# A change to a kernel

A Trainium2 kernel in raw Bass. Each change is traced through the code before it is run; then its result is given, and at the end why.

## The inputs

From the reference program:

~~~python
D_MODEL = 1024
BATCH = 1
SEQ = 256
DEPTH = 1
DEC_BATCH = 1
DEC_SEQ = 1024
PAST_LEN = 256
GRID_W = 64
EPS = 1e-6
D_HY = 512
HY_SHORT = 3
N_BANDS = 8
FILT_EMB = 1 + 2 * N_BANDS
FILT_HID = 64
DECAY_SLOW = -math.log(1e-2) / 1.5
DECAY_FAST = -math.log(1e-2) / 0.3
D_FN = 512
N_FN_GROUPS = 4
FN_GROUP = D_FN // N_FN_GROUPS
D_RG = 1024
N_RG_BLOCKS = 8
RG_BLOCK = D_RG // N_RG_BLOCKS
RG_CONV = 4
RG_C = 8.0
D_FF = -(-8 * D_MODEL // (3 * 256)) * 256
D_IN = 3 * D_HY + D_FN + 2 * D_RG + 3 * D_MODEL
SPLITS = (3 * D_HY, 3 * D_HY + D_FN, 3 * D_HY + D_FN + D_RG, 3 * D_HY + D_FN + 2 * D_RG)
kernel_name = 'hybrid_hyena_fnet_rglru_prefix_step'
_drawn_inputs = setup_inputs
def setup_inputs(seed: int = 0) -> dict:
    key = jax.random.key(seed)
    ks = iter(jax.random.split(key, 48))
    def nrm(shape, scale):
        return jax.random.normal(next(ks), shape, jnp.float32) * scale
    D = D_MODEL
    lam_u = jax.random.uniform(next(ks), (DEPTH, 2, D_RG), jnp.float32, 0.9, 0.999)
    return {
        'x_prompt': nrm((BATCH, SEQ, D), 1.0),
        'x_sample': nrm((DEC_BATCH, DEC_SEQ, D), 1.0),
        'c': nrm((DEC_BATCH, D), 1.0),
        'state_rglru': nrm((DEC_BATCH, DEPTH, 2, D_RG), 0.5),
        'c_ctx': nrm((D,), 1.0),
        'norm1_g': 1.0 + nrm((DEPTH, D), 0.02),
        'norm2_g': 1.0 + nrm((DEPTH, D), 0.02),
        'w_ada': nrm((DEPTH, D, 6 * D), 0.5 * D ** -0.5),
        'b_ada': nrm((DEPTH, 6 * D), 0.01),
        'w_in': nrm((DEPTH, D, D_IN), D ** -0.5),
        'hy_conv_w': nrm((DEPTH, HY_SHORT, 3 * D_HY), HY_SHORT ** -0.5),
        'hy_conv_b': nrm((DEPTH, 3 * D_HY), 0.01),
        'hy_f_w1': nrm((DEPTH, FILT_EMB, FILT_HID), FILT_EMB ** -0.5),
        'hy_f_b1': nrm((DEPTH, FILT_HID), 0.1),
        'hy_f_w2': nrm((DEPTH, FILT_HID, FILT_HID), FILT_HID ** -0.5),
        'hy_f_b2': nrm((DEPTH, FILT_HID), 0.1),
        'hy_f_w3': nrm((DEPTH, FILT_HID, 4 * D_HY), FILT_HID ** -0.5),
        'hy_f_freq': 1.0 + nrm((DEPTH, FILT_HID), 0.1),
        'hy_bias': nrm((DEPTH, 2, D_HY), 0.1),
        'w_a': nrm((DEPTH, D_HY, D), D_HY ** -0.5),
        'w_b': nrm((DEPTH, D_FN, D), D_FN ** -0.5),
        'rg_conv_w': nrm((DEPTH, RG_CONV, D_RG), RG_CONV ** -0.5),
        'rg_conv_b': nrm((DEPTH, D_RG), 0.01),
        'rg_wr': nrm((DEPTH, 2, N_RG_BLOCKS, RG_BLOCK, RG_BLOCK), RG_BLOCK ** -0.5),
        'rg_br': nrm((DEPTH, 2, D_RG), 0.01),
        'rg_wi': nrm((DEPTH, 2, N_RG_BLOCKS, RG_BLOCK, RG_BLOCK), RG_BLOCK ** -0.5),
        'rg_bi': nrm((DEPTH, 2, D_RG), 0.01),
        'rg_lam': jnp.log(lam_u) - jnp.log1p(-lam_u),
        'w_c': nrm((DEPTH, D_RG, D), D_RG ** -0.5),
        'w_o': nrm((DEPTH, D, D), D ** -0.5),
        'w_gu': nrm((DEPTH, D, 2 * D_FF), D ** -0.5),
        'w_down': nrm((DEPTH, D_FF, D), D_FF ** -0.5),
        'final_g': 1.0 + nrm((D,), 0.02),
    }
def setup_inputs(seed=0):
    import zlib
    import numpy as np
    out = dict(_drawn_inputs(seed))
    spreads = {}
    factors = {'state_rglru': 8.0,
     'norm1_g': 3.687,
     'norm2_g': 8.0,
     'rg_br': 29.325,
     'rg_bi': 26.166,
     'final_g': 7.554,
     'rg_conv_b': 6.258}
    for name, (base, spread) in spreads.items():
        noise = np.random.default_rng([zlib.crc32(name.encode()), seed]).standard_normal(out[name].shape)
        drawn = base * np.exp(spread * noise) if base else spread * noise
        out[name] = __import__('jax').numpy.asarray(drawn.astype(out[name].dtype))
    for name, factor in factors.items():
        out[name] = (out[name] * factor).astype(out[name].dtype)
    return out
~~~

## The kernel

This version passes the check below. Parts that the changes do not touch are left out, as marked.

~~~python
import math
from contextlib import ExitStack
import numpy as np
import concourse.bass as bass
from concourse import mybir
F32 = mybir.dt.float32
F32R = mybir.dt.float32r
ALU = mybir.AluOpType
ACT = mybir.ActivationFunctionType
AX_X = mybir.AxisListType.X
P = 128
D = 1024
KD = D // P
LAT, CTX = 1024, 256
T = LAT + CTX
NL, NC = LAT // P, CTX // P
NT = NL + NC
PIECES = [(0, 512, 0), (512, 1024, 0), (1024, 1280, 1)]
SEQS = [(0, LAT, 0), (LAT, T, 1)]
D_HY = 512
CH = D_HY // P
# ... lines 22 to 25 left out
FILT_EMB, FILT_HID = 17, 64
FH = 9 + 3
PAD_LAT, PAD_CTX, PAD_T = 2, 2 + LAT + 2, 2 + LAT + 2 + CTX + 2
HALF_GROUPS = 24
ADA_FIRST = 8
ROWS_FIRST = ADA_FIRST // 2
QUAD, QUADS = 32, 4
# ... lines 33 to 38 stand in the diff
V_HY = V_BADA + 48
V_LAM = V_HY + 64
V_HB = V_LAM + 2 * KD
V_SEL = V_HB + 8
V_ALL = V_SEL + 2
R_CONV, R_CONVB, R_BR, R_BI, R_ST = 512, 516, 517, 519, 521
# ... lines 45 to 130 left out
    sums = []
# ... lines 132 to 167 left out
    def add(self, ins):
        ins.then_inc(self.sem, 1)
        self.n += 1
    def settle(self):
        if self.n:
            self.eng.wait_ge(self.sem, self.n)
# ... lines 174 to 181 left out
    def add(self, out, a, b):
        self.chain.loose(self.dve.tensor_tensor(out, a, b, ALU.add))
# ... lines 184 to 191 left out
class MixUnits:
    def __init__(self, base, units):
        self.base, self.units = list(base), units
    def uses(self, b):
        return len([j for j in range(self.units) if j % MIX_BANKS == b])
    def bank(self, j):
        return j % MIX_BANKS
    def nth(self, it, j):
        b = j % MIX_BANKS
        return it * self.uses(b) + (self.base[b] + j // MIX_BANKS)
    def after(self, passes):
        return [self.base[b] + passes * self.uses(b) for b in range(MIX_BANKS)]
def places(buf, width, first=0):
    def at(a, b=None, step=1):
# ... lines 206 to 211 left out
def spectrum_places(buf):
    def at(name):
# ... lines 214 to 218 left out
def inverse_places(buf):
    def at(name, a=None, b=None):
        part = 0 if "re" in name else 1
# ... lines 222 to 233 left out
BLOCKS = [((0, 2, 4, 6), slice(0, 8, 2)), ((8, 9, 10, 11), slice(8, 12)), ((1, 3, 5, 7), slice(1, 8, 2))]
def build_program(nc, dr):
    ctx = ExitStack()
    with ctx:
        def sem(name):
            return ctx.enter_context(nc.semaphore(name))
        def sb(stack, name, shape, dt=F32):
            return stack.enter_context(nc.sbuf_tensor(name, shape, dt))
        w_raw = [sb(ctx, f"w_raw{s}", [P, D]) for s in range(2)]
        w_hi = [sb(ctx, f"w_hi{s}", [P, D], F32R) for s in range(2)]
        w_lo = [sb(ctx, f"w_lo{s}", [P, D], F32R) for s in range(2)]
# ... lines 245 to 252 stand in the diff
        vec = sb(ctx, "vec", [P, V_ALL])
        mod = sb(ctx, "mod", [P, 48, 2])
        norm_a = sb(ctx, "norm_a", [P, KD, 2])
        fin = sb(ctx, "fin", [P, KD, 2])
        ones = sb(ctx, "ones", [P, P])
        eps = sb(ctx, "eps", [P, 1])
# ... lines 259 to 262 left out
        sp_w = sb(ctx, "sp_w", [P, 6, 2 * KD])
        sp_pos = sb(ctx, "sp_pos", [P, 2 * KD])
        sp_neg = sb(ctx, "sp_neg", [P, 2 * KD])
        cvec = sb(ctx, "cvec", [P, KD, 2])
        csilu = sb(ctx, "csilu", [P, KD, QUAD])
        banks = ctx.enter_context(nc.psum_tensor("ps", [P, 8 * 512], F32))
        ps = [banks[:, 512 * b:512 * b + 512] for b in range(8)]
# ... lines 270 to 276 stand in the diff
        ada_w += ada_early
        st = ExitStack()
        x_in = sb(st, "x_in", [P, KD, T])
        x_sq_sum = sb(st, "x_sq_sum", [P, T])
        x_sq = [sb(st, f"x_sq{s}", [P, T]) for s in range(2)]
        rstd_ctx = x_sq[1][:, LAT:T]
        f_bias = sb(st, "f_bias", [P, 2])
        u_t = [sb(st, f"u_t{s}", [P, 512]) for s in range(2)]
        rstd_col = sb(st, "rstd_col", [P, 2 * NT])
# ... lines 286 to 292 stand in the diff
        decay = sb(st, "decay", [P, NT, P])
        w3 = sb(st, "w3", [P, 2 * P])
        taps = sb(st, "taps", [P, NT, 2, P])
        tsum = sb(st, "tsum", [P, NT, P])
# ... lines 297 to 300 left out
        taps_sq_b = kstage[:, 0:2 * NT, :]
        st.close()
        st = ExitStack()
# ... lines 304 to 313 left out
        st = ExitStack()
# ... lines 315 to 322 left out
        st = ExitStack()
# ... lines 324 to 341 left out
        st = ExitStack()
# ... lines 343 to 362 left out
        st = ExitStack()
# ... lines 364 to 367 left out
        st = ExitStack()
# ... lines 369 to 382 left out
        x_loaded = [sem(f"x_loaded{k}") for k in range(KD)]
# ... lines 384 to 396 left out
        proj_done = [sem(f"proj_done{b}") for b in range(3)]
        proj_free = [sem(f"proj_free{b}") for b in range(3)]
        mix_done = [sem(f"mix_done{b}") for b in range(MIX_BANKS)]
        mix_free = [sem(f"mix_free{b}") for b in range(MIX_BANKS)]
# ... lines 401 to 404 left out
        consts_set = sem("consts_set")
        csilu_set = sem("csilu_set")
        arg_ready = sem("arg_ready")
        sin_ready = sem("sin_ready")
        ada_row_ready = sem("ada_row_ready")
        mod_ready = sem("mod_ready")
        sp_ready = sem("sp_ready")
        sp_e, sp_l = sem("sp_e"), sem("sp_l")
        sq_ready = sem("sq_ready")
        x_sq_summed = sem("x_sq_summed")
        rms_ready, diag_ready, norm_ready = sem("rms_ready"), sem("diag_ready"), sem("norm_ready")
# ... lines 416 to 439 left out
        f_done = [sem(f"f_done{b}") for b in range(8)]
        f_free = [sem(f"f_free{b}") for b in range(8)]
        ahi_ready, act_ready = sem("ahi_ready"), sem("act_ready")
        sq3_ready, sq3_summed = sem("sq3_ready"), sem("sq3_summed")
# ... lines 444 to 454 stand in the diff
        u2 = MixUnits(u1_last.after(1), 12 + 5 + 3 + 12)
        RG_UNIT, FN1_UNIT, FN2_UNIT = (0, 12 + 5 + 3), 12, 12 + 5
        u3 = MixUnits(u2.after(KD // 2), 2 * (3 + 6 + 5))
        out_base = u3.after(CH)
        NORM_BANKS = (1, 2, 3)
        LAST = FFN_STEPS - 1
        END_SUM = (ps[3][:, 0:8], ps[5][:, 0:8], ps[0][:, 0:4])
        END_RSTD = (ps[4][:, 0:512], ps[5][:, 0:512], ps[0][:, 0:256])
# ... lines 463 to 465 left out
        def mix(b):
            return ps[FIRST_MIX + b]
        Z_ORDER = [2, 3, 0, 1] + list(range(4, 16))
# ... lines 469 to 486 left out
        def _(sp):
# ... lines 488 to 492 left out
            sp.dma_start(feats[:], dr["feats"]).then_inc(filt1_in, 16)
            sp.dma_start(f_w1[:], dr["f_w1"]).then_inc(filt1_in, 16)
            sp.dma_start(f_vec[:], dr["f_vec"]).then_inc(filt_in, 16)
            sp.dma_start(f_w2[:], dr["f_w2"]).then_inc(filt_in, 16)
            sp.dma_start(vec[:], dr["vec"]).then_inc(vec_in, 16)
            sp.dma_start(x_in[:, 0, :], dr["x"][0]).then_inc(x_loaded[0], 16)
            sp.dma_start(cvec[:], dr["cvec"]).then_inc(cvec_in, 16)
            for k in range(1, KD):
                sp.dma_start(x_in[:, k, :], dr["x"][k]).then_inc(x_loaded[k], 16)
# ... lines 502 to 507 left out
            sp.wait_ge(ada_row_ready, 1)
            for g in range(2):
                sp.dma_start(ada_w[g][:], dr["w_ada"][ADA_FIRST + g]).then_inc(ada_in[g], 16)
            for stored in (k_stored, za_stored, zb_stored, zc_stored, gate_stored, hy_stored[0], hy_stored[1]):
                sp.sem_inc(stored, 16)
            sp.wait_ge(h_ready, 3 * KD)
            def load_taps(i):
                sp.dma_start(w3[:], dr["w3"][i]).then_inc(w3_in, 16)
                sp.dma_start(decay[:], dr["decay"][i]).then_inc(decay_in, 16)
            def l1_pass(i, last):
# ... lines 518 to 524 left out
                if not last:
                    sp.wait_ge(ada_row_ready, i + (ROWS_FIRST + 1))
# ... lines 527 to 649 left out
        def _(pool):
# ... lines 651 to 653 left out
            nc.gpsimd.memset(zero_col[:], 0.0).then_inc(consts_set, 1)
            for ready in [hy_conved, xr_ready, zc_ready, z_ready] + f_free:
                pool.sem_inc(ready, 1)
            pool.wait_ge(consts_set, 3)
# ... lines 658 to 666 left out
            with pool.Fori(1, OUT_TILE0 // 2 + 1) as m:
                for s in range(2):
                    pool.wait_ge(proj_done[2], 2 * m + s)
# ... lines 670 to 690 left out
        def _(pe):
            mm = nc.tensor.matmul
# ... lines 693 to 696 left out
            def projection(use, ws, xs, cols, made=None, pieces=(0, 1, 2)):
                for b in pieces:
                    a, e, _ = PIECES[b]
                    pe.wait_ge(proj_free[b], use)
# ... lines 701 to 705 left out
                    ins.then_inc(proj_done[b], 1)
# ... lines 707 to 711 left out
            def mix_unit(units, it, j):
                b = units.bank(j)
                pe.wait_ge(mix_free[b], units.nth(it, j))
                return mix(b), mix_done[b]
            def ada_row_unit(units, it, j, slots, loads):
                out, done = mix_unit(units, it, j)
                for n, slot in enumerate(slots):
                    pe.wait_ge(ada_in[slot], loads)
                    for k in range(KD):
                        g = k % QUADS
                        ins = mm(out[QUAD * g:QUAD * g + QUAD, n * 256:(n + 1) * 256], csilu[:, k, :],
                                 ada_w[slot][:, k * 256:(k + 1) * 256], start=k < QUADS, stop=k >= KD - QUADS)
                ins.then_inc(done, 1)
            def ada_turn_unit(units, it, j, rows, at, width):
                out, done = mix_unit(units, it, j)
                pe.wait_ge(ada_row_ready, rows)
                for q in range(width // P):
# ... lines 729 to 762 stand in the diff
                    o = out[:, s * P:(s + 1) * P]
                    re, im = a_buf[:, q, :], a_buf[:, IMAG_AT[q], :] if HAS_IMAG[q] else None
                    terms = [(0, re), (1, im)] if not imag else [(2, re), (0, im)]
                    terms = [x for x in terms if x[1] is not None]
                    for n, (m, part) in enumerate(terms):
                        ins = mm(o, mats[:, q, m, :], part, start=n == 0, stop=n == len(terms) - 1)
                ins.then_inc(done, 1)
            pe.wait_ge(consts_in, 16)
            def taps_units(units, it, j0, loads):
                pe.wait_ge(w3_in, loads)
                for group in ((0, 1), (2, 3), (4,)):
                    banks_of = [mix_unit(units, it, j0 + j) for j in group]
# ... lines 775 to 783 stand in the diff
            def l1_pass(i, units, it, last):
                ada_row_unit(units, it, 0, range(2), 16 * i + 32)
                pe.wait_ge(fa_ready, 2 * i + 1)
                for j in range(3):
                    fwd_unit(units, it, 1 + j, range(4 * j, 4 * j + 4), False, f_a, fwd)
                projection_tile(2 * i + 1, 1)
                out, done = mix_unit(units, it, 4)
                pe.wait_ge(ss_ready, i + 1)
                for seq in range(2):
                    ins = mm(out[:, 2 * seq:2 * seq + 2], ss_k[:, seq, :], ones[:, 0:2], start=True, stop=True)
                ins.then_inc(done, 1)
# ... lines 795 to 806 left out
            def fnet_channels(c):
                pe.wait_ge(fn_const_in, 32)
                pe.wait_ge(fna_ready, c + 1)
                for j in range(5):
                    out, done = mix_unit(u2, c, FN1_UNIT + j)
# ... lines 812 to 824 left out
                    ins.then_inc(done, 1)
            def fnet_tokens(c):
                for j in range(5):
                    pe.wait_ge(mix_free[u2.bank(FN1_UNIT + j)], u2.nth(c, FN1_UNIT + j) + 1)
                for j in range(3):
                    out, done = mix_unit(u2, c, FN2_UNIT + j)
# ... lines 831 to 834 left out
                    ins.then_inc(done, 1)
            with pe.Fori(0, KD // 2) as m:
                for s in range(2):
# ... lines 838 to 844 left out
                    for j in range(12):
                        out, done = mix_unit(u2, m, RG_UNIT[s] + j)
                        a, e, _ = PIECES[j % 3]
                        mm(out[:, 0:e - a], rpack[s][:, (j // 3) * P:(j // 3 + 1) * P], xr[:, a:e],
                           start=True, stop=True).then_inc(done, 1)
# ... lines 850 to 1033 left out
        def _(act):
            own = Chain(act, act_step)
            fn = nc.scalar.activation
            def take_mix(units, it, j):
                b = units.bank(j)
                act.wait_ge(mix_done[b], units.nth(it, j) + 1)
                return mix(b), mix_free[b]
            def mix_taken(units, it, j):
                act.wait_ge(mix_free[units.bank(j)], units.nth(it, j) + 1)
            def take_proj(use, b):
                act.wait_ge(proj_done[b], use + 1)
                return ps[b], proj_free[b]
# ... lines 1046 to 1059 stand in the diff
                    act.wait_ge(x_sq_summed, k - 2)
# ... lines 1061 to 1098 stand in the diff
                    n = KD * p + k
                    if U_BY_ACT[n]:
                        if n >= 2:
                            act.wait_ge(h_ready, n - 1)
                        fn(u_t[n % 2][:, 0:e - a], x_in[:, k, a:e], ACT.Identity, bias=mod[:, k, seq:seq + 1],
                           scale=norm_a[:, k, seq:seq + 1]).then_inc(u_act, 1)
                    if p < 2:
                        fn(h_hi[:, k, a:e], x_in[:, k, a:e], ACT.Identity, bias=mod[:, k, seq:seq + 1],
                           scale=norm_a[:, k, seq:seq + 1]).then_inc(hi_ready, 1)
                    else:
                        act.wait_ge(u_ready, u_made(n, False))
                        fn(h_hi[:, k, a:e], u_t[n % 2][:, 0:e - a], ACT.Identity,
                           bias=mod[:, k, seq:seq + 1]).then_inc(hi_ready, 1)
            own.restart()
            def conv_base(tile, s):
                act.wait_ge(hy_stored[s], 8 * tile + (16 - 8 * s))
                act.wait_ge(proj_done[0], tile + 2)
                act.wait_ge(proj_done[1], tile + 2)
                fn(hout[s][:, 0:LAT], banks[:, 0:LAT], ACT.Identity, bias=vec[:, bass.ds(4 * tile + (V_HY + 3), 1)],
                   scale=vec[:, bass.ds(4 * tile + (V_HY + 1), 1)]).then_inc(hy_base, 1)
                act.wait_ge(vec_in, 16)
                act.wait_ge(proj_done[2], tile + 2)
                fn(hout[s][:, LAT:T], ps[2][:, 0:CTX], ACT.Identity, bias=vec[:, bass.ds(4 * tile + (V_HY + 3), 1)],
                   scale=vec[:, bass.ds(4 * tile + (V_HY + 1), 1)]).then_inc(hy_base, 1)
            def into_padded(use, dst):
                for b, (a, e, seq) in enumerate(PIECES):
                    src, free = take_proj(use, b)
                    at = PAD_CTX if seq else PAD_LAT + a
                    fn(dst[:, at:at + e - a], src[:, 0:e - a], ACT.Copy).then_inc(free, 1)
# ... lines 1128 to 1131 left out
            def take_k(units, it, unit, j, imag):
                src, free = take_mix(units, it, unit)
                base = FH * imag + 4 * j
                fn(kstage[:, base:base + 4, :].rearrange("p a c -> p (a c)"), src, ACT.Copy).then_inc(free, 1)
            def l1_pass(i, units, it, last):
                conv_base(2 * i, 0)
                src, free = take_mix(units, it, 0)
                act.wait_ge(mod_ready, i + ROWS_FIRST)
                own(fn(ada_row[:, :], src[:, :], ACT.Copy))
                act.sem_inc(free, 1)
                act.sem_inc(ada_row_ready, 1)
# ... lines 1143 to 1146 left out
                src, free = take_mix(units, it, 4)
                fn(k_root[:, bass.ds(i, 1), :], src[:, 0:4].unsqueeze(1), ACT.Sqrt, bias=eps[:, 0:1]).then_inc(free, 1)
                for j in range(3):
                    take_k(units, it, 5 + j, j, 1)
                for j in (1, 2, 3, 5, 6, 7):
                    mix_taken(units, it, j)
                act.sem_inc(k_ready, 1)
                if not last:
                    taps_squares(i + 1)
                own.restart()
            taps_squares(0)
# ... lines 1158 to 1163 stand in the diff
                for j in range(5):
                    src, free = take_mix(u2, c, FN1_UNIT + j)
                    fn(fn_c[:, 2 * j:2 * j + 2, :, :].rearrange("p a b c -> p (a b c)"), src[:, 0:512],
                       ACT.Copy).then_inc(free, 1)
            def take_fnet_tokens(c):
                for j in range(3):
                    src, free = take_mix(u2, c, FN2_UNIT + j)
# ... lines 1171 to 1178 left out
                    fn(dst, src, ACT.Copy).then_inc(free, 1)
            with act.Fori(0, KD // 2) as m:
                for s in range(2):
# ... lines 1182 to 1187 left out
                    for b, (a, e, _) in enumerate(PIECES):
                        src, free = take_proj(2 * n + (L2_TILE0 + 2), b)
                        fn(g_ry[:, a:e], src[:, 0:e - a], ACT.Gelu_apprx_tanh).then_inc(free, 1)
# ... lines 1191 to 1193 left out
                    for j in range(12):
                        d, which = j // 6, j // 3 % 2
                        a, e, _ = PIECES[j % 3]
                        src, free = take_mix(u2, m, RG_UNIT[s] + j)
                        bias = (R_BR, R_BI)[which] + d
                        fn((r_b, i_b)[which][d][:, a:e], src[:, 0:e - a], ACT.Sigmoid,
                           bias=rpack[s][:, bias:bias + 1]).then_inc(free, 1)
# ... lines 1201 to 1207 left out
                    for d in range(2):
                        act.wait_ge(m2_ready, 2 * n + (d + 1))
                        fn(r_b[d][:], r_b[d][:], ACT.Sqrt).then_inc(root_ready, 1)
# ... lines 1211 to 1213 left out
            def round_z(n):
# ... lines 1215 to 1217 left out
                fn(dst, raw[:], ACT.Copy).then_inc(zhi_ready, 1)
            def l3_pass(c, last):
                for order in range(2):
                    j0 = 14 * order
                    def gate(g, pieces=(0, 1, 2)):
                        n = 3 * order + g
                        act.wait_ge(gate_stored, 96 * c + 16 * (n + 1))
                        for b in pieces:
                            a, e, _ = PIECES[b]
                            src, free = take_proj(6 * c + (L3_TILE0 + 1 + n), b)
                            fn(g_st[:, a:e], src[:, 0:e - a], ACT.Sigmoid).then_inc(free, 1)
# ... lines 1229 to 1233 left out
                    for j in range(3):
                        src, free = take_mix(u3, c, j0 + j)
                        w = min(4, NT - 4 * j)
                        fn(ztok[:, 4 * j:4 * j + w, :].rearrange("p a c -> p (a c)"), src[:, 0:w * P],
                           ACT.Copy).then_inc(free, 1)
# ... lines 1239 to 1341 left out
            def end_root(p):
                a, e, _ = PIECES[p]
                act.wait_ge(ms3_ready, p + 1)
                fn(rstd_end[:, a // 64:e // 64], END_SUM[p], ACT.Sqrt, bias=eps[:, 0:1],
                   scale=1.0 / D).then_inc(root3_ready, 1)
            def end_diag(p):
# ... lines 1348 to 1353 left out
                for t in range((e - a) // P):
                    at = a // 64 + 2 * t
# ... lines 1356 to 1385 left out
        def _(dve):
            own = Chain(dve, dve_step)
            bf = Butterfly(dve, own)
            tt, ts, stt = nc.vector.tensor_tensor, nc.vector.tensor_scalar, nc.vector.scalar_tensor_tensor
            def take_mix(units, it, j):
                b = units.bank(j)
                dve.wait_ge(mix_done[b], units.nth(it, j) + 1)
                return mix(b), mix_free[b]
            def mix_taken(units, it, j):
                dve.wait_ge(mix_free[units.bank(j)], units.nth(it, j) + 1)
            def proj_taken(use):
                for b in range(3):
                    dve.wait_ge(proj_free[b], use + 1)
            dve.wait_ge(filt_in, 32)
            ts(f_bias[:, :], f_vec[:, 0:2], f_vec[:, 2:3], None, ALU.mult).then_inc(f_bias_set, 1)
            def sum_square(k):
                dve.wait_ge(sq_ready, k + 1)
                if k >= 2:
# ... lines 1404 to 1413 stand in the diff
                    own(stt(x, n, -part, x, ALU.mult, ALU.add))
                ts(x, x, PI_BELOW, -PI_BELOW, ALU.min, ALU.max).then_inc(arg_ready, 1)
            def softplus(part):
                w = [sp_w[:, n, :] for n in range(6)]
                if part == 0:
                    dve.wait_ge(vec_in, 16)
                    lam = vec[:, V_LAM:V_LAM + 16]
                    own(ts(w[0], lam, -1.0, None, ALU.mult))
                    own(tt(w[1], lam, w[0], ALU.min))
                    own(ts(w[0], w[0], 0.0, None, ALU.max))
                    dve.sem_inc(sp_ready, 1)
                if part == 1:
                    dve.wait_ge(sp_e, 1)
                    own(ts(w[3], w[2], 1.0, None, ALU.add))
                    dve.sem_inc(sp_ready, 1)
                    own(ts(w[5], w[3], 1.0, None, ALU.subtract))
                    own(ts(sp_pos[:], w[5], 0.0, None, ALU.is_equal))
                    own(tt(w[5], w[5], sp_pos[:], ALU.add))
                    own(nc.vector.reciprocal(w[5], w[5]))
                if part == 2:
                    dve.wait_ge(sp_l, 1)
                    own(tt(w[4], w[4], sp_pos[:], ALU.add))
                    own(tt(w[4], w[4], w[5], ALU.mult))
                    own(tt(w[4], w[4], w[2], ALU.mult))
# ... lines 1438 to 1452 stand in the diff
            tt(rstd_diag[:, :, :], ident[:, :].unsqueeze(1).to_broadcast([P, NT, P]),
               rstd_col[:, :].rearrange("p (t s) -> p t s", s=2)[:, :, 0:1].to_broadcast([P, NT, P]),
               ALU.mult).then_inc(diag_ready, 1)
            def ada_add(units, it, j, group, n):
                src, free = take_mix(units, it, j)
                tt(mod[:, bass.ds(2 * group, n), :], src[:, 0:2 * n].rearrange("p (a b) -> p a b", a=n),
                   vec[:, bass.ds(2 * group + V_BADA, n)].unsqueeze(2).to_broadcast([P, n, 2]),
# ... lines 1460 to 1477 stand in the diff
                            vec[:, gain:gain + KD], ALU.add, ALU.mult))
            def norm_piece(p, x, root, u_at, shift_chunk, made, rounded, ready):
                a, e, seq = PIECES[p]
                for k in range(KD + 1):
# ... lines 1482 to 1491 left out
            dve.sem_inc(norm_ready, 1)
            for p, (a, e, seq) in enumerate(PIECES):
                for k in range(KD + 1):
                    n = KD * p + k
                    if k < KD:
                        if n >= 2:
                            dve.wait_ge(h_ready, n - 1)
                        if p < 2 and not U_BY_ACT[n]:
                            ts(u_t[n % 2][:, 0:e - a], x_in[:, k, a:e], norm_a[:, k, seq:seq + 1],
                               mod[:, k, seq:seq + 1], ALU.mult, ALU.add).then_inc(u_ready, 1)
                        elif p == 2:
                            if k == 0:
                                dve.wait_ge(proj_free[2], 1)
# ... lines 1505 to 1520 left out
            def conv_sides(tile, s):
# ... lines 1522 to 1531 left out
                for b in range(3):
                    dve.sem_inc(proj_free[b], 1)
                dve.sem_inc(hy_conved, 1)
            def depthwise(out, src, taps_at, bias, count, left, last_sem):
                for a, e, seq in SEQS:
                    at = (PAD_CTX if seq else PAD_LAT) - left
                    own.add(ts(out[:, a:e], src[:, at:at + e - a], taps_at(0), bias, ALU.mult, ALU.add))
                own.settle()
                for k in range(1, count):
                    for a, e, seq in SEQS:
                        at = (PAD_CTX if seq else PAD_LAT) - left + k
# ... lines 1543 to 1545 left out
                dve.sem_inc(last_sem, 1)
# ... lines 1547 to 1552 left out
            def make_taps(units, it, j0, loads):
                dve.wait_ge(decay_in, loads)
                for j in range(5):
                    src, free = take_mix(units, it, j0 + j)
# ... lines 1557 to 1562 left out
                    ins.then_inc(free, 1)
# ... lines 1564 to 1567 left out
                dve.sem_inc(taps_ready, 1)
            def l1_pass(i, units, it, last):
# ... lines 1570 to 1572 left out
                for j in range(3):
                    dve.wait_ge(mix_done[units.bank(1 + j)], units.nth(it, 1 + j) + 1)
                first_stage(tsum, f_a, f_t)
                dve.sem_inc(fa_ready, 1)
# ... lines 1577 to 1582 left out
            def sum_squares(i):
# ... lines 1584 to 1589 left out
                own(tt(sq[:, 0:2, :], sq[:, 0:2, :], sq[:, 2:4, :], ALU.add))
                own(tt(ss_k[:, 0, :], sq[:, 0, :], sq[:, 1, :], ALU.add))
                dve.sem_inc(ss_ready, 1)
            def even_stage():
                own(tt(tsum[:, :, :], taps[:, :, 0, :], taps[:, :, 1, :], ALU.add))
                first_stage(tsum, f_a, f_t)
                dve.sem_inc(fa_ready, 1)
            make_taps(u_taps, 0, 0, 16)
            even_stage()
            own.restart()
# ... lines 1600 to 1605 stand in the diff
            mix_taken(u1_last, 0, 4)
            roots = k_root[:, :, :]
            own(tt(k_bias[:].rearrange("p (n s) -> p n s", s=4), roots,
                   vec[:, V_HB:V_HB + 8].unsqueeze(2).to_broadcast([P, 8, 4]), ALU.mult))
            own(nc.vector.reciprocal(k_scale[:], roots.rearrange("p n s -> p (n s)")))
            own.restart()
            def fnet_first_stage(c):
# ... lines 1613 to 1618 left out
                dve.sem_inc(fna_ready, 1)
            with dve.Fori(0, KD // 2) as m:
                for s in range(2):
# ... lines 1622 to 1636 left out
                    dve.sem_inc(xr_used, 1)
# ... lines 1638 to 1653 left out
                    dve.sem_inc(zc_ready, 1)
                    own.restart()
            def split_z(n):
                at = Z_ORDER.index(n)
                if n == 3:
                    dve.wait_ge(z_split, at)
                dve.wait_ge(zhi_ready, at + 1)
# ... lines 1661 to 1664 left out
                tt(lo, raw_z(n)[0][:], hi.bitcast(F32), ALU.subtract).then_inc(z_split, 1)
            def l3_pass(c, last):
                for order in range(2):
# ... lines 1668 to 1675 left out
                    dve.sem_inc(hya_ready, 1)
                    real_dft_odd(bf, places(ztok, P), places(hy_y, P), spectrum)
                    own.settle()
                    dve.sem_inc(hya_ready, 1)
# ... lines 1680 to 1914 left out
def filter_constants():
    f32 = np.float32
    feats, windows = [], []
# ... lines 1918 to 1925 left out
    return np.concatenate(feats, axis=1).astype(f32), np.concatenate([decay, decay], axis=0)
def columns(v):
    return np.ascontiguousarray(v.reshape(-1, P).T)
def tiles(w):
    n = w.shape[1] // P
    return w.reshape(KD, P, n, P).transpose(2, 1, 0, 3).reshape(n, P, D)
def kernel(x_prompt, x_sample, c, state_rglru, c_ctx, norm1_g, norm2_g, w_ada, b_ada, w_in,
           hy_conv_w, hy_conv_b, hy_f_w1, hy_f_b1, hy_f_w2, hy_f_b2, hy_f_w3, hy_f_freq, hy_bias,
           w_a, w_b, rg_conv_w, rg_conv_b, rg_wr, rg_br, rg_wi, rg_bi, rg_lam, w_c, w_o,
           w_gu, w_down, final_g):
    import concourse.bacc as bacc
# ... lines 1937 to 1942 stand in the diff
    order = list(range(16)) + [x for n in range(8) for x in (16 + n, 24 + n)] + list(range(32, 56))
    def narrow(w):
        return w.reshape(4, P, 4, 2, P).transpose(2, 1, 3, 0, 4).reshape(4, P, D)
    t_gu, t_down = tiles(np.asarray(w_gu)[0]), np.asarray(w_down)[0].reshape(FF, P, D)
    ffn = [x for s in range(FFN_STEPS) for x in
           (t_gu[2 * s], t_gu[FF + 2 * s], t_gu[2 * s + 1], t_gu[FF + 2 * s + 1], t_down[2 * s], t_down[2 * s + 1])]
    weights = np.concatenate([t_in[order], narrow(np.asarray(w_b)[0]), tiles(np.asarray(w_c)[0]),
                              narrow(np.asarray(w_a)[0]), tiles(np.asarray(w_o)[0]), np.stack(ffn)], axis=0)
    hy = np.concatenate([np.asarray(hy_conv_w)[0], np.asarray(hy_conv_b)], axis=0)
# ... lines 1952 to 1958 left out
    vec = np.concatenate([columns(np.asarray(norm1_g)[0]), columns(np.asarray(norm2_g)[0]),
# ... lines 1960 to 1963 left out
    per_chunk = [np.asarray(rg_conv_w)[0], np.asarray(rg_conv_b), np.asarray(rg_br)[0], np.asarray(rg_bi)[0],
                 np.asarray(state_rglru)[0, 0]]
    vectors = np.concatenate(per_chunk, axis=0).reshape(-1, KD, P).transpose(1, 2, 0)
    rpack = np.concatenate([mats, vectors], axis=2)
    w3 = np.asarray(hy_f_w3)[0].reshape(FILT_HID, 2, 2, CH, P).transpose(1, 3, 0, 2, 4).reshape(8, FILT_HID, 2 * P)
    arrays = {
        "x": tokens.T.reshape(KD, P, T),
        "cvec": cond.reshape(2, KD, P).transpose(2, 1, 0),
        "w_ada": np.asarray(w_ada)[0].reshape(KD, P, HALF_GROUPS, 256).transpose(2, 1, 0, 3)
                 .reshape(HALF_GROUPS, P, KD * 256),
        "weights": weights,
# ... lines 1975 to 1981 stand in the diff
        "feats": feats,
        "decay": decay,
        "ident": np.eye(P, dtype=np.float32),
        "fwd": fwd,
        "inv": inv,
# ... lines 1987 to 2001 left out
~~~

## The check

Each version is built for the chip and then run in the instruction-level simulator with its race detector on. The run must end, and the outputs must be finite and agree with the reference within bounds. A version can fail by a data race, a semaphore race, a deadlock, NaN or inf, wrong values, a read of memory that it has not written, or a refusal by the build. The simulator fills memory that was never written with NaN and refuses most reads of bytes that still belong to an earlier tile.

## Change 1, to the kernel above

~~~diff
--- before.py
+++ after.py
@@ -33,6 +33,9 @@
 U_BY_ACT = [n < 2 * KD and n % KD in (1, 3, 5) for n in range(3 * KD)]
 def u_made(n, by_act):
     return U_BY_ACT[:n + 1].count(by_act)
+HALF_T = T // 2
+HALF_TILES = ((0, 1, 4, 5, 8), (2, 3, 6, 7, 9))
+HALF_PIECES = [(0, 512), (512, HALF_T)]
 FIRST_MIX = 3
 MIX_BANKS = 5
 V_N1, V_N2, V_FG, V_BADA = 0, KD, 2 * KD, 3 * KD
@@ -245,8 +248,8 @@
         st = ExitStack()
         ada_early = [sb(st, f"ada_early{s}", [P, KD * 256]) for s in range(2, ADA_FIRST)]
         feats = sb(st, "feats", [FILT_EMB, T])
-        h1f = sb(st, "h1f", [FILT_HID, T])
-        arg, turns = sb(st, "arg", [P, T]), sb(st, "turns", [P, T])
+        h1f = sb(st, "h1f", [P, HALF_T])
+        arg, turns = sb(st, "arg", [P, HALF_T]), sb(st, "turns", [P, HALF_T])
         st.close()
         h_hi = sb(ctx, "h_hi", [P, KD, T], F32R)
         h_lo = sb(ctx, "h_lo", [P, KD, T], F32R)
@@ -270,7 +273,7 @@
         fwd_stack = ExitStack()
         fwd = sb(fwd_stack, "fwd", [P, FH, 3, P])
         filt_ada = sb(fwd_stack, "filt_ada", [P, T])
-        h2f = filt_ada[:, :]
+        h2f = filt_ada[:, 0:HALF_T]
         ada_row = sb(fwd_stack, "ada_row", [P, 512])
         ada_w = [sb(fwd_stack, f"ada_w{s}", [P, KD * 256]) for s in range(2)]
         ident = sb(fwd_stack, "ident", [P, P])
@@ -286,7 +289,8 @@
         rstd_diag = sb(st, "rstd_diag", [P, NT, P])
         f_vec = sb(st, "f_vec", [P, 3])
         f_w1 = sb(st, "f_w1", [FILT_EMB, FILT_HID])
-        f_w2 = sb(st, "f_w2", [FILT_HID, P])
+        f_w2 = sb(st, "f_w2", [P, FILT_HID])
+        ada_rows = [ada_row] + [sb(st, f"ada_row{r}", [P, 512]) for r in range(1, ROWS_FIRST)]
         st.close()
         st = ExitStack()
         hout = [sb(st, f"hout{s}", [P, T]) for s in range(2)]
@@ -444,11 +448,11 @@
         ms3_ready, root3_ready, recip3_ready = sem("ms3_ready"), sem("root3_ready"), sem("recip3_ready")
         diag3_ready, rstd3_ready, ident_again = sem("diag3_ready"), sem("rstd3_ready"), sem("ident_again")
         y_out = sem("y_out")
-        FILT_UNIT = (0, 1, 2, 4, 5, 6)
-        SQUARES_UNIT = 3
-        ROW_UNIT = tuple(range(7, 7 + 2 * ROWS_FIRST, 2))
-        TURN_UNIT = tuple(range(8, 8 + 2 * ROWS_FIRST, 2))
-        u_setup = MixUnits([0] * MIX_BANKS, 6 + 1 + 2 * ROWS_FIRST)
+        FILT_UNIT = (0, 1, 2, 3)
+        SQUARES_UNIT = 4
+        ROW_UNIT = tuple(range(5, 5 + ROWS_FIRST))
+        TURN_UNIT = 5 + ROWS_FIRST
+        u_setup = MixUnits([0] * MIX_BANKS, 6 + ROWS_FIRST)
         u_taps = MixUnits(u_setup.after(1), 5)
         u1 = MixUnits(u_taps.after(1), 1 + 1 + 3 + 5 + 3 + 1)
         u1_last = MixUnits(u1.after(7), 1 + 1 + 3 + 3 + 1)
@@ -729,34 +733,52 @@
                     ins = mm(out[:, 2 * q:2 * q + 2], ada_row[:, at + q * P:at + (q + 1) * P],
                              vec[:, V_SEL:V_SEL + 2], start=True, stop=True)
                 ins.then_inc(done, 1)
+            def filter_layer(layer, w_at, rows_at):
+                for j, (a, e) in enumerate(HALF_PIECES):
+                    out, done = mix_unit(u_setup, 0, FILT_UNIT[2 * layer + j])
+                    for half in range(2):
+                        rows = slice(half * FILT_HID, (half + 1) * FILT_HID)
+                        ins = mm(out[rows, 0:e - a], w_at(rows), rows_at(half, rows, a, e), start=True, stop=True)
+                    ins.then_inc(done, 1)
+            def row_product(r):
+                ada_row_unit(u_setup, 0, ROW_UNIT[r], [2 * r, 2 * r + 1], 16)
+            def row_turn(r):
+                if r == 0:
+                    mix_unit(u_setup, 0, TURN_UNIT)
+                pe.wait_ge(ada_row_ready, r + 1)
+                b = u_setup.bank(TURN_UNIT)
+                for q in range(4):
+                    ins = mm(mix(b)[:, 8 * r + 2 * q:8 * r + 2 * q + 2], ada_rows[r][:, q * P:(q + 1) * P],
+                             vec[:, V_SEL:V_SEL + 2], start=True, stop=True)
+                if r == ROWS_FIRST - 1:
+                    ins.then_inc(mix_done[b], 1)
             pe.wait_ge(filt1_in, 32)
-            for j, (a, e, _) in enumerate(PIECES):
-                out, done = mix_unit(u_setup, 0, FILT_UNIT[j])
-                mm(out[0:FILT_HID, 0:e - a], f_w1[:, :], feats[:, a:e], start=True, stop=True).then_inc(done, 1)
+            filter_layer(0, lambda rows: f_w1[:, :], lambda half, rows, a, e: feats[:, half * HALF_T + a:half * HALF_T + e])
             pe.wait_ge(consts_set, 3)
+            out, done = mix_unit(u_setup, 0, SQUARES_UNIT)
+            pe.wait_ge(x_sq_summed, KD - 1)
+            for tile in range(NT):
+                ins = mm(out[:, 2 * tile:2 * tile + 2], x_sq_sum[:, tile * P:(tile + 1) * P], ones[:, 0:2],
+                         start=True, stop=True)
+            ins.then_inc(done, 1)
             pe.wait_ge(filt_in, 32)
             pe.wait_ge(sin_ready, 1)
-            for j, (a, e, _) in enumerate(PIECES):
-                out, done = mix_unit(u_setup, 0, FILT_UNIT[3 + j])
-                mm(out[:, 0:e - a], f_w2[:, :], h1f[:, a:e], start=True, stop=True).then_inc(done, 1)
+            filter_layer(1, lambda rows: f_w2[rows, :], lambda half, rows, a, e: h1f[rows, a:e])
             pe.wait_ge(csilu_set, 2)
+            row_product(0)
+            pe.wait_ge(diag_ready, 1)
+            for b, (a, e, _) in enumerate(PIECES):
+                mm(ps[b][:, 0:e - a], ones[:],
+                   rstd_diag[:, a // P:e // P, :].rearrange("p t m -> p (t m)"),
+                   start=True, stop=True).then_inc(proj_done[b], 1)
+            row_product(1)
+            row_product(2)
             pe.wait_ge(vec_in, 16)
-            for r in range(ROWS_FIRST):
-                ada_row_unit(u_setup, 0, ROW_UNIT[r], [2 * r, 2 * r + 1], 16)
-                if r == 0:
-                    out, done = mix_unit(u_setup, 0, SQUARES_UNIT)
-                    pe.wait_ge(x_sq_summed, KD - 1)
-                    for tile in range(NT):
-                        ins = mm(out[:, 2 * tile:2 * tile + 2], x_sq_sum[:, tile * P:(tile + 1) * P], ones[:, 0:2],
-                                 start=True, stop=True)
-                    ins.then_inc(done, 1)
-                ada_turn_unit(u_setup, 0, TURN_UNIT[r], r + 1, 0, 512)
-                if r == 1:
-                    pe.wait_ge(diag_ready, 1)
-                    for b, (a, e, _) in enumerate(PIECES):
-                        mm(ps[b][:, 0:e - a], ones[:],
-                           rstd_diag[:, a // P:e // P, :].rearrange("p t m -> p (t m)"),
-                           start=True, stop=True).then_inc(proj_done[b], 1)
+            row_turn(0)
+            row_turn(1)
+            row_product(3)
+            row_turn(2)
+            row_turn(3)
             def fwd_unit(units, it, j, qs, imag, a_buf, mats):
                 out, done = mix_unit(units, it, j)
                 for s, q in enumerate(qs):
@@ -775,9 +797,10 @@
                     for s in range(2):
                         for half, j in enumerate(group):
                             out, done = banks_of[half]
-                            tile = 2 * j + s
-                            rows = slice(half * FILT_HID, (half + 1) * FILT_HID)
-                            ins = mm(out[:, s * 256:(s + 1) * 256], h2f[rows, tile * P:(tile + 1) * P], w3[rows, :],
+                            row_half = int(2 * j + s in HALF_TILES[1])
+                            at = HALF_TILES[row_half].index(2 * j + s)
+                            rows = slice(row_half * FILT_HID, (row_half + 1) * FILT_HID)
+                            ins = mm(out[:, s * 256:(s + 1) * 256], h2f[rows, at * P:(at + 1) * P], w3[rows, :],
                                      start=True, stop=True)
                             if s == 1:
                                 ins.then_inc(done, 1)
@@ -1046,14 +1069,18 @@
             act.wait_ge(cvec_in, 16)
             fn(csilu[:, :, 0:2], cvec[:], ACT.Silu).then_inc(csilu_set, 1)
             def take_filter(layer):
-                rows = P if layer else FILT_HID
                 if layer:
                     act.wait_ge(sin_ready, 1)
                 act.wait_ge(f_bias_set, 1)
-                for j, (a, e, _) in enumerate(PIECES):
-                    src, free = take_mix(u_setup, 0, FILT_UNIT[3 * layer + j])
-                    fn(arg[0:rows, a:e], src[0:rows, 0:e - a], ACT.Identity, bias=f_bias[0:rows, layer:layer + 1],
-                       scale=f_vec[0:rows, 2:3]).then_inc(free, 1)
+                for j, (a, e) in enumerate(HALF_PIECES):
+                    src, free = take_mix(u_setup, 0, FILT_UNIT[2 * layer + j])
+                    fn(arg[:, a:e], src[:, 0:e - a], ACT.Identity, bias=f_bias[:, layer:layer + 1],
+                       scale=f_vec[:, 2:3]).then_inc(free, 1)
+            def take_row(r):
+                src, free = take_mix(u_setup, 0, ROW_UNIT[r])
+                own(fn(ada_rows[r][:, :], src[:, :], ACT.Copy))
+                act.sem_inc(free, 1)
+                act.sem_inc(ada_row_ready, 1)
             for k in range(KD):
                 act.wait_ge(x_loaded[k], 16)
                 if k >= 3:
@@ -1061,38 +1088,28 @@
                 fn((x_sq[k % 2] if k else x_sq_sum)[:], x_in[:, k, :], ACT.Square).then_inc(sq_ready, 1)
                 if k == 1:
                     take_filter(0)
-                if k == 3:
-                    act.wait_ge(sp_ready, 1)
-                    fn(sp_w[:, 2, :], sp_w[:, 1, :], ACT.Exp).then_inc(sp_e, 1)
-                    act.wait_ge(sp_ready, 2)
-                    fn(sp_w[:, 4, :], sp_w[:, 3, :], ACT.Ln).then_inc(sp_l, 1)
-                if k == KD - 3:
-                    act.wait_ge(arg_ready, 1)
-                    fn(h1f[:, :], arg[0:FILT_HID, :], ACT.Sin).then_inc(sin_ready, 1)
+            act.wait_ge(arg_ready, 1)
+            fn(h1f[:, :], arg[:, :], ACT.Sin).then_inc(sin_ready, 1)
+            act.wait_ge(consts_set, 3)
+            src, free = take_mix(u_setup, 0, SQUARES_UNIT)
+            own(fn(rstd_col[:, :], src[:, 0:2 * NT], ACT.Sqrt, bias=eps[:, 0:1], scale=1.0 / D))
+            act.sem_inc(free, 1)
+            act.sem_inc(rms_ready, 1)
             take_filter(1)
-            act.wait_ge(consts_set, 3)
-            for r in range(ROWS_FIRST):
-                src, free = take_mix(u_setup, 0, ROW_UNIT[r])
-                act.wait_ge(mod_ready, r)
-                own(fn(ada_row[:, :], src[:, :], ACT.Copy))
-                act.sem_inc(free, 1)
-                act.sem_inc(ada_row_ready, 1)
-                if r == 0:
-                    src, free = take_mix(u_setup, 0, SQUARES_UNIT)
-                    own(fn(rstd_col[:, :], src[:, 0:2 * NT], ACT.Sqrt, bias=eps[:, 0:1], scale=1.0 / D))
-                    act.sem_inc(free, 1)
-                    act.sem_inc(rms_ready, 1)
-                if r == 1:
-                    act.wait_ge(arg_ready, 2)
-                    fn(h2f[:, :], arg[:, :], ACT.Sin).then_inc(sin_ready, 1)
+            take_row(0)
+            act.wait_ge(proj_done[2], 1)
+            fn(rstd_ctx, ps[2][:, 0:CTX], ACT.Copy).then_inc(proj_free[2], 1)
+            take_row(1)
+            act.wait_ge(arg_ready, 2)
+            fn(h2f, arg[:, :], ACT.Sin).then_inc(sin_ready, 1)
+            take_row(2)
+            take_row(3)
             def round_normed(p, u_at, shift_chunk, made, rounded):
                 a, e, seq = PIECES[p]
                 for k in range(KD):
                     act.wait_ge(made, KD * p + k + 1)
                     fn(h_hi[:, k, a:e], u_at(k, a, e), ACT.Identity,
                        bias=mod[:, shift_chunk + k, seq:seq + 1]).then_inc(rounded, 1)
-            act.wait_ge(proj_done[2], 1)
-            fn(rstd_ctx, ps[2][:, 0:CTX], ACT.Copy).then_inc(proj_free[2], 1)
             act.wait_ge(norm_ready, 1)
             for p, (a, e, seq) in enumerate(PIECES):
                 for k in range(KD):
@@ -1158,6 +1175,10 @@
             with act.Fori(0, 7) as i:
                 l1_pass(i, u1, i, False)
             l1_pass(7, u1_last, 0, True)
+            act.wait_ge(sp_ready, 1)
+            fn(sp_w[:, 2, :], sp_w[:, 1, :], ACT.Exp).then_inc(sp_e, 1)
+            act.wait_ge(sp_ready, 2)
+            fn(sp_w[:, 4, :], sp_w[:, 3, :], ACT.Ln).then_inc(sp_l, 1)
             act.wait_ge(rin_zero, 1)
             act.wait_ge(k_stored, 16 * 9)
             def take_fnet_channels(c):
@@ -1404,10 +1425,9 @@
                     dve.wait_ge(x_sq_summed, k - 1)
                 tt(x_sq_sum[:], x_sq_sum[:], x_sq[k % 2][:], ALU.add).then_inc(x_sq_summed, 1)
             def reduce_angle(layer):
-                rows = P if layer else FILT_HID
-                for j in range(3):
-                    mix_taken(u_setup, 0, FILT_UNIT[3 * layer + j])
-                x, n = arg[0:rows, :], turns[0:rows, :]
+                for j in range(2):
+                    mix_taken(u_setup, 0, FILT_UNIT[2 * layer + j])
+                x, n = arg[:, :], turns[:, :]
                 own(ts(n, x, 1.0 / (2 * math.pi), ROUND, ALU.mult, ALU.add))
                 own(ts(n, n, ROUND, None, ALU.subtract))
                 for part in TWO_PI:
@@ -1438,15 +1458,9 @@
                     own(tt(w[4], w[4], w[0], ALU.add))
                     own(ts(sp_pos[:], w[4], RG_C, None, ALU.mult))
                     own(ts(sp_neg[:], w[4], -RG_C, None, ALU.mult))
-            sum_square(1)
-            softplus(0)
+            for k in range(1, KD):
+                sum_square(k)
             reduce_angle(0)
-            softplus(1)
-            for k in range(2, KD):
-                sum_square(k)
-                if k == 4:
-                    softplus(2)
-            reduce_angle(1)
             dve.wait_ge(rms_ready, 1)
             own(nc.vector.reciprocal(rstd_col[:, :], rstd_col[:, :]))
             dve.wait_ge(ident_in, 16)
@@ -1460,18 +1474,21 @@
                    ALU.add).then_inc(free, 1)
                 dve.wait_ge(free, units.nth(it, j) + 1)
                 dve.sem_inc(mod_ready, 1)
+            reduce_angle(1)
+            for p in range(2):
+                a, e, _ = PIECES[p]
+                dve.wait_ge(proj_done[p], 1)
+                for k in range(KD):
+                    dve.wait_ge(x_loaded[k], 16)
+                    own.add(tt(x_in[:, k, a:e], x_in[:, k, a:e], ps[p], ALU.mult))
+                own.settle()
+                dve.sem_inc(proj_free[p], 1)
             dve.wait_ge(vec_in, 16)
-            for r in range(ROWS_FIRST):
-                ada_add(u_setup, 0, TURN_UNIT[r], 2 * r, 4)
-                if r in (1, 2):
-                    p = r - 1
-                    a, e, _ = PIECES[p]
-                    dve.wait_ge(proj_done[p], 1)
-                    for k in range(KD):
-                        dve.wait_ge(x_loaded[k], 16)
-                        own.add(tt(x_in[:, k, a:e], x_in[:, k, a:e], ps[p], ALU.mult))
-                    own.settle()
-                    dve.sem_inc(proj_free[p], 1)
+            src, free = take_mix(u_setup, 0, TURN_UNIT)
+            own(tt(mod[:, 0:4 * ROWS_FIRST, :], src[:, 0:8 * ROWS_FIRST].rearrange("p (a b) -> p a b", b=2),
+                   vec[:, V_BADA:V_BADA + 4 * ROWS_FIRST].unsqueeze(2).to_broadcast([P, 4 * ROWS_FIRST, 2]), ALU.add))
+            dve.sem_inc(free, 1)
+            dve.sem_inc(mod_ready, ROWS_FIRST)
             def norm_scale(gain, scale_chunk):
                 for s in range(2):
                     own(stt(norm_a[:, :, s], mod[:, scale_chunk:scale_chunk + KD, s], 1.0,
@@ -1600,6 +1617,8 @@
             with dve.Fori(0, 7) as i:
                 l1_pass(i, u1, i, False)
             l1_pass(7, u1_last, 0, True)
+            for part in range(3):
+                softplus(part)
             for a, e in ((0, PAD_LAT), (PAD_LAT + LAT, PAD_CTX), (PAD_CTX + CTX, PAD_T)):
                 own(nc.vector.memset(rin[:, a:e], 0.0))
             dve.sem_inc(rin_zero, 1)
@@ -1937,6 +1956,7 @@
     from concourse.bass_utils import run_bass_kernel_spmd
     fwd, inv, fn_ch, fn_t = dft_constants()
     feats, decay = filter_constants()
+    feats = np.concatenate([feats[:, t * P:(t + 1) * P] for half in HALF_TILES for t in half], axis=1)
     tokens = np.concatenate([np.asarray(x_sample)[0], np.asarray(x_prompt)[0]], axis=0)
     cond = np.stack([np.asarray(c)[0], np.asarray(c_ctx)])
     t_in = tiles(np.asarray(w_in)[0])
@@ -1975,7 +1995,7 @@
         "vec": vec,
         "rpack": rpack,
         "f_w1": np.asarray(hy_f_w1)[0],
-        "f_w2": np.tile(np.asarray(hy_f_w2)[0], (1, 2)),
+        "f_w2": np.tile(np.asarray(hy_f_w2)[0], (2, 1)),
         "f_vec": np.tile(np.stack([np.asarray(hy_f_b1)[0], np.asarray(hy_f_b2)[0], np.asarray(hy_f_freq)[0]], axis=1),
                          (2, 1)),
         "w3": np.concatenate([w3, w3], axis=1),
~~~

### Trace

**1. The diff, hunk by hunk.**
- Constants: `HALF_T` = 640. `HALF_TILES` = (0,1,4,5,8) and (2,3,6,7,9). `HALF_PIECES` = (0,512), (512,640).
- SBUF: `h1f`, `arg` and `turns` become [128,640]. `h2f` is 640 columns of `filt_ada`. `f_w2` becomes [128,64]. Three new `ada_rows` of 2 KiB per partition join the `x_in` stack.
- Units: `u_setup` shrinks from 15 units to 10.
- PE: filter layers run in halves, squares move earlier, row products and turns are split, and all turns share one bank. `taps_units` picks its row half by tile.
- ACT: rows go to separate buffers, Exp and Ln move after the l1 passes, and the `rstd_ctx` copy moves up.
- DVE: softplus moves, `reduce_angle(1)` moves, and one add covers all the rows.
- Host: `feats` is permuted and `f_w2` is tiled along axis 0.

**2. Do the bank counts still agree?** Bank is j % 5.
- FILT 0..3 use banks 0..3, SQUARES 4 uses bank 4, ROW 5..8 use banks 0..3, and TURN 9 uses bank 4.
- Each bank has two uses. The second waits for `mix_free` >= 1, and ACT's `take_filter` or the squares `act.sem_inc(free, 1)` gives it.
- `u_setup.after(1)` yields 2 for every bank. Each unit is freed once, the turn by `dve.sem_inc(free, 1)`, so `u_taps` starts consistent.

**3. Deadlock in setup?**
- ACT squares k = 3 waits `x_sq_summed` >= 1, and k = 7 waits >= 5. DVE now runs `sum_square(1..7)` straight through, each waiting `sq_ready` >= k+1, so the two advance together.
- At k = 1 ACT takes filter layer 0, which needs only PE's first units and `f_bias_set`.
- DVE `reduce_angle(0)` raises `arg_ready` to 1, and ACT's Sin raises `sin_ready` to 1.
- PE squares need `x_sq_summed` >= 7, exactly the number of increments. ACT takes them and raises `rms_ready`; DVE raises `diag_ready`.
- PE runs layer 1 and `row_product(0)` before waiting on diag. Neither needs anything behind DVE's diag.
- ACT then does `take_filter(1)`, row 0, the `rstd_ctx` copy, row 1, the second Sin, and rows 2 and 3.
- PE's order of products 1, 2, turns 0, 1, product 3, turns 2, 3 waits on `ada_row_ready` 1, 2, 3, 4 in step with ACT. No cycle appears.

**4. Are `mod` and the counts right?** Turn r writes columns 8r..8r+7, so r = 3 ends at 31. DVE reads `src[:, 0:32]` as 16 by 2 into `mod[:, 0:16, :]`. The only `then_inc` is on the last turn; the Trainium skill's tensor engine page says matmuls complete in program order, so it covers the earlier turns. `mod_ready` rises by 4, and pass 0 waits `i + ROWS_FIRST` = 4 before overwriting `ada_row`. `ada_row_ready` also ends at 4, as pass 0's SP wait of 5 expects.

**5. Are the new bytes written before being read?**
- `f_vec` holds 128 rows, so `f_bias` and the scales exist for both halves. Layer 0 fills PSUM rows 0..63 and 64..127, so all of `arg` is written over 640 columns. `f_w2` is duplicated in partitions 64..127 by `np.tile(..., (2, 1))`, and both operands of the second half start at partition 64.
- `ada_rows[r]` is written by `take_row(r)` before `ada_row_ready` reaches r+1.
- `h2f` is written before rows 2 and 3 on ACT, and PE passes their `ada_row_ready` before taps.

**6. Do overlays bite?** `arg` starts 49152 + 5120 + 2560 = 56832 bytes into the early stack, inside `h_lo`. The last ACT Sin precedes `take_row(2)`, whose completion gates PE's turns, DVE's `mod` and then `norm_ready`, which closes the reuse. The `ada_rows` region is reused by later stacks. Tap loads wait `h_ready` at 24, after the turns. Early writers in the left-out Pool lines cannot be judged, nor can the full space sum; growth on that stack is 6144 - 256 bytes.

**7. Is softplus ready for its consumers?** DVE part 0 raises `sp_ready`, ACT answers with `sp_e`, DVE raises `sp_ready` to 2, ACT answers with `sp_l`. Both sides sit right after `l1_pass(7)`. `rin_zero` is raised after part 2, and ACT waits for it before the RG loop. `sp_w`, `sp_pos` and `sp_neg` belong to `ctx`, so no later stack takes them.

**8. Does filter layer 1 collide in PSUM?** Its two matmuls use row tiles 0 and 64 in one bank, but outputs `out[0:64]` and `out[64:128]`. Those are different quadrants. The PSUM page's measured collision needs one bank and one quadrant, though the vendor sentence it quotes forbids different row tiles on one bank more broadly. A question mark remains, weaker than the next one.

**9. `taps_units`, by hand.** Output is `out[:, s * 256:(s + 1) * 256]`, all four quadrants, with K rows from `row_half`.
- Group (0,1): j = 0 has tiles 0, 1, both half 0; j = 1 has tiles 2, 3, both half 1. The row tiles use separate banks.
- Group (2,3): tiles 4, 5 are half 0 and tiles 6, 7 half 1. Again separate banks.
- Group (4,): s = 0 is tile 8, half 0, `h2f[0:64, 512:640]`, columns 0..255. s = 1 is tile 9, half 1, `h2f[64:128, 512:640]`, columns 256..511 of the same bank.

Before the change `half` was 0 for both tiles of j = 4, so they shared a row tile.

**10. Does anything separate tiles 8 and 9?** The printed loop issues them consecutively with no wait, and `then_inc` follows only s = 1. The Trainium skill's tensor engine page has matmuls of different row groups run concurrently, starting about 4 ns apart. Its PSUM page reports that two TensorE writes from different row tiles of one tiling mode into one bank and quadrant raise a collision at four or more fp32 columns. Here there are 256 columns each. In-order completion does not prevent that overlap. The values themselves are right: index 4 in each half is the correct tile, and the `feats` permutation matches.

**11. Weighing.** Semaphores, values and lifetimes close on the printed lines. The j = 4 unit, met first in setup taps and again in the passes that call it, puts two unordered row tiles into one bank over all quadrants; layer 1's diagonal pair ranks below it. The forecast is a PSUM bank conflict, with doubt about whether the detector models concurrency inside TensorE.

Verdict before the run: it fails with a data race (chance of passing: 42 in 100).

### Result

The version failed with a data race.

~~~text
PsumBankConflict: PSUM bank conflict (core 0): PE WRITE(ps) and the earlier PE WRITE(ps) both use PSUM bank 7, partitions 0-31, and nothing orders them: the earlier instruction is PE instruction #182 and engine PE is only synchronized with PE instructions through #101. PSUM collision: two Tensor Engine matmuls from different row tiles (stationary operands at SBUF partitions 0 and 64, tiling mode 64x128) write the same PSUM bank quadrant (partitions 0-127 and 0-127) without ordering. The PE array runs different row tiles of one tiling mode concurrently; on trn2 this is NRT error 1004 (PSUM_COLLISION) at 4 or more fp32 columns per matmul and silently wrong sums at 1-2 columns.
Prior Instruction I-1238 :  PE Matmult wait:S[mix_free4]>=2 out=[dt.float32@ps_set+3584:[[4096, 128], [1, 256]]] in=[dt.float32@w3_set:[[256, 64], [1, 256]], dt.float32@filt_ada_set+512:[[1280, 64], [1, 128]]] start_tensor_calc=True stop_tensor_calc=True tile_size=(64, 128) tile_position=(0, 0) 
Current Instruction I-1239 :  PE Matmult out=[dt.float32@ps_set+3840:[[4096, 128], [1, 256]]] in=[dt.float32@w3_set+16384:[[256, 64], [1, 256]], dt.float32@filt_ada_set+82432:[[1280, 64], [1, 128]]] start_tensor_calc=True stop_tensor_calc=True tile_size=(64, 128) tile_position=(64, 0)  update:S[mix_done4]++1
~~~

## Trying a fix

Steps 9 and 10 found this: I-1238 is tile 8 at stationary partition 0, I-1239 tile 9 at partition 64, both in bank 7 under `mix_free4`/`mix_done4`. Both tiles need one row half; six-tile halves sharing tiles 8 and 9 supply that without new semaphores.

~~~diff
--- before.py
+++ after.py
@@ -34,6 +34,6 @@
 def u_made(n, by_act):
     return U_BY_ACT[:n + 1].count(by_act)
-HALF_T = T // 2
-HALF_TILES = ((0, 1, 4, 5, 8), (2, 3, 6, 7, 9))
+HALF_T = 6 * P
+HALF_TILES = ((0, 1, 4, 5, 8, 9), (8, 9, 2, 3, 6, 7))
 HALF_PIECES = [(0, 512), (512, HALF_T)]
 FIRST_MIX = 3
@@ -754,5 +754,6 @@
                     ins.then_inc(mix_done[b], 1)
             pe.wait_ge(filt1_in, 32)
-            filter_layer(0, lambda rows: f_w1[:, :], lambda half, rows, a, e: feats[:, half * HALF_T + a:half * HALF_T + e])
+            filter_layer(0, lambda rows: f_w1[:, :],
+                         lambda half, rows, a, e: feats[:, half * (T - HALF_T) + a:half * (T - HALF_T) + e])
             pe.wait_ge(consts_set, 3)
             out, done = mix_unit(u_setup, 0, SQUARES_UNIT)
@@ -1957,5 +1958,5 @@
     fwd, inv, fn_ch, fn_t = dft_constants()
     feats, decay = filter_constants()
-    feats = np.concatenate([feats[:, t * P:(t + 1) * P] for half in HALF_TILES for t in half], axis=1)
+    feats = np.concatenate([feats[:, t * P:(t + 1) * P] for t in HALF_TILES[0] + HALF_TILES[1][2:]], axis=1)
     tokens = np.concatenate([np.asarray(x_sample)[0], np.asarray(x_prompt)[0]], axis=0)
     cond = np.stack([np.asarray(c)[0], np.asarray(c_ctx)])
~~~

`row_half` becomes 1 for tiles 8 and 9, so every unit of `taps_units` keeps one row tile. The half windows of `feats` are columns 0..767 and 512..1279, overlapping exactly on tiles 8 and 9. `h1f`, `arg` and `turns` grow to 768 columns, still below the 1280 before the change, and no count moves. The remaining risk is a later fault, likely in left-out lines or the moved overlays, that this one hid. A pass is expected. Chance of passing: 82 in 100.

The patched version passed the check.

The pass confirms that tiles 8 and 9 can both be read from the second row half, and that the wider buffers fit; it was not run on a chip. The patch cures the fault without added waits. It gives up the split without overlap: each half computes 768 columns instead of 640, and the first half's copies of tiles 8 and 9 go unread. `filter_layer(1, ...)` keeps two row tiles in one bank, in different quadrants.

## Why change 1 failed

The PSUM page of the Trainium skill decides the case: two TensorE writes from different row tiles of one tiling mode into one bank and quadrant collide unless software orders them. Before the change `half` was 0 for both tiles of group `(4,)`, so one row tile made both writes. A chip would be harmed: the page measured error 1004 at four or more fp32 columns, and each matmul here writes 256.

The trace in hindsight. Steps 9 and 10 decided it, and they hold: unit j = 4 was worked by hand down to the columns, the rows and the missing wait.

The doubt in step 11 about whether the detector models concurrency inside TensorE is settled: it does. Step 8's second suspicion, `filter_layer` writing different quadrants from two row tiles, was ranked lower. That layer is issued earlier and was not the reported conflict, and the patched version still has it. The simulator accepts it; for the chip, the vendor sentence quoted on the PSUM page remains broader than the measured quadrant rule. Step 6 left early Pool writers and the space sum open because their lines are left out; the patched version passed with both.

To carry over. When a change splits a matmul's contraction rows into two partition halves, list for each PSUM bank the matmuls that write it between waits, each with the start partition of its stationary operand and the output quadrants it writes. Two different row tiles of one tiling mode that write one bank and quadrant can collide even at disjoint columns when nothing orders them.
